# A change to a kernel

A Trainium2 kernel in Tile for eight cores. Each change is traced through the code before it is run; then its result is given, and at the end why.

## The inputs

From the reference program:

~~~python
D_MODEL = 2048
BATCH = 1
SEQ = 1024
DEPTH = 1
N_META = 16
D_ATTN = D_MODEL // 2
D_LRU = D_MODEL // 2
N_HEADS = 8
HEAD_DIM = D_ATTN // (2 * N_HEADS)
V_DIM = 2 * HEAD_DIM
N_LRU_BLOCKS = 8
LRU_BLOCK = D_LRU // N_LRU_BLOCKS
CONV_WIDTH = 4
LRU_C = 8.0
N_BUCKETS = 32
MAX_DISTANCE = 128
Q_BLOCK = 128
NORM_EPS = 1e-6
SUBLN_EPS = 1e-5
D_IN = 4 * D_ATTN + 2 * D_LRU
NEG_INF = -1e30
kernel_name = "hymba_diffattn_rglru_block"
_first_inputs = setup_float32
_narrow_inputs = setup_float32
~~~

The reference program's inputs, by name, type and shape, before any split over the cores:

~~~text
x: bfloat16 [1, 1024, 2048]
meta_tokens: bfloat16 [16, 2048]
rel_bias: bfloat16 [32, 8]
norm_g: bfloat16 [1, 2048]
w_in: bfloat16 [1, 2048, 6144]
conv_w: bfloat16 [1, 4, 1024]
conv_b: bfloat16 [1, 1024]
w_a: bfloat16 [1, 8, 128, 128]
b_a: bfloat16 [1, 1024]
w_x: bfloat16 [1, 8, 128, 128]
b_x: bfloat16 [1, 1024]
lru_lambda: bfloat16 [1, 1024]
lam_q1: bfloat16 [1, 64]
lam_k1: bfloat16 [1, 64]
lam_q2: bfloat16 [1, 64]
lam_k2: bfloat16 [1, 64]
subln_g: bfloat16 [1, 128]
w_out: bfloat16 [1, 2048, 2048]
final_g: bfloat16 [2048]
~~~

## The kernel

This version passes the check below.

~~~python
import math
import numpy as np
from concourse import mybir
import concourse.bass as bass
from concourse.masks import make_identity
BF = mybir.dt.bfloat16
F32 = mybir.dt.float32
ACT = mybir.ActivationFunctionType
ALU = mybir.AluOpType
AX = mybir.AxisListType
G = [list(range(8))]
W8 = ("core_a", "core_b", "hbm")
D = 2048
KT = 16
NM = 16
NT = 8
def input_shard_spec():
    return {
        "rel_bias": (None, W8),
        "conv_w": (None, None, W8),
        "conv_b": (None, W8),
        "b_a": (None, W8),
        "b_x": (None, W8),
        "lru_lambda": (None, W8),
        "w_a": (None, W8, None, None),
        "w_x": (None, W8, None, None),
        "w_out": (None, None, W8),
        "final_g": (W8,),
    }
def buckets():
    d = np.arange(128)
    big = 16 + (np.log(np.maximum(d, 1).astype(np.float32) / np.float32(16)) / np.float32(math.log(8.0)) * np.float32(16)).astype(np.int32)
    return np.where(d < 16, d, np.minimum(big, 31))
def kernel(tc, ins, outs):
    nc = tc.nc
    out = outs[0]
    x = ins["x"][0]
    from contextlib import ExitStack
    es = ExitStack()
    with es:
        cst = es.enter_context(tc.sbuf_pool(name="cst", bufs=1))
        wk = es.enter_context(tc.sbuf_pool(name="wk", bufs=2))
        ps = es.enter_context(tc.psum_pool(name="ps", bufs=4))
        att_all = [cst.tile([128, 8, 128], BF, name=f"att_all{j}") for j in range(NT)]
        CH = [(0, 2), (2, 5), (5, 8)]
        rec_all = [cst.tile([128, 8, (b - a) * 128], BF, name=f"rec_all{i}") for i, (a, b) in enumerate(CH)]
        z_all = [cst.tile([128, 8, 129], F32, name=f"z_all{j}") for j in range(NT)]
        cc = es.enter_context(tc.collective(replica_groups=G, shared_outs=[t[:] for t in att_all + rec_all + z_all], sems=19))
        sems = list(cc.sems)
        def allgather(dst, src):
            s = sems.pop()
            inc = cc.remote_dma_broadcast_einops(dst[:], src, remote_sem=s, repeat="R p f -> S p R f")
            cc.wait_inc(s, inc, acquire=[dst[:]])
        es.enter_context(tc.manual_schedule(engines={mybir.EngineType.PE, mybir.EngineType.SP, mybir.EngineType.Pool}))
        ident = cst.tile([128, 128], BF, name="ident")
        make_identity(nc, ident[:])
        identf = cst.tile([128, 128], F32, name="identf")
        make_identity(nc, identf[:])
        anti = cst.tile([128, 128], BF, name="anti")
        nc.gpsimd.memset(anti[:], 0.0)
        nc.gpsimd.affine_select(out=anti[:], in_=anti[:], compare_op=ALU.not_equal, fill=1.0, base=-127,
                                pattern=[[1, 128]], channel_multiplier=1)
        ones = cst.tile([128, 128], F32, name="ones")
        nc.vector.memset(ones[:], 1.0)
        mhalf = cst.tile([128, 1], F32, name="mhalf")
        nc.vector.memset(mhalf[:], -0.5)
        xts = {}
        def load_x(j):
            t = wk.tile([128, D], BF, name="xt", bufs=5)
            nc.sync.dma_start(out=t[:], in_=x[j * 128:(j + 1) * 128, :])
            xts[j] = t
        wt = cst.tile([128, KT, 6, 128], BF, name="wt")
        wv = ins["w_in"][0].rearrange("(k p) (s c) -> p k s c", p=128, s=6)
        def load_w(s):
            nc.sync.dma_start(out=wt[:, :, s, :], in_=wv[:, :, s, bass.ds(pid * 128, 128)])
        pr = cst.tile([24, 128], BF, name="pr")
        xm = wk.tile([128, D], BF, name="xt", bufs=5)
        lams = cst.tile([128, 4, 64], BF, name="lams")
        rb_row = cst.tile([1, 32], BF, name="rb_row")
        wa = cst.tile([128, 2, 128], BF, name="wa")
        nc.scalar.dma_start(out=xm[0:NM, :], in_=ins["meta_tokens"][:, :])
        nc.scalar.dma_start(out=pr[0:16, :], in_=ins["norm_g"][0].rearrange("(k p) -> k p", p=128))
        nc.scalar.dma_start(out=rb_row[:], in_=ins["rel_bias"][:, :].rearrange("a b -> b a"))
        load_x(0)
        load_x(1)
        pid = nc.sync.partition_id()
        load_w(1)
        load_w(0)
        load_x(2)
        load_x(3)
        load_x(4)
        load_w(2)
        load_w(3)
        load_w(4)
        load_w(5)
        nc.gpsimd.dma_start(out=pr[16:20, :], in_=ins["conv_w"][0])
        for i, n in enumerate(["conv_b", "b_a", "b_x", "lru_lambda"]):
            nc.gpsimd.dma_start(out=pr[20 + i:21 + i, :], in_=ins[n][:, :])
        nc.gpsimd.dma_start(out=wa[:, 0, :], in_=ins["w_a"][0, 0])
        nc.gpsimd.dma_start(out=wa[:, 1, :], in_=ins["w_x"][0, 0])
        sg_row = cst.tile([1, 128], BF, name="sg_row")
        nc.sync.dma_start(out=sg_row[:], in_=ins["subln_g"][:, :])
        for i, n in enumerate(["lam_q1", "lam_k1", "lam_q2", "lam_k2"]):
            nc.sync.dma_start(out=lams[:, i, :], in_=ins[n][0].partition_broadcast(128))
        rb = cst.tile([1, 32], F32, name="rb")
        nc.gpsimd.tensor_copy(rb[:], rb_row[:])
        nc.gpsimd.tensor_scalar(rb[:], rb[:], rb[:, 31:32], None, ALU.subtract)
        rtab = cst.tile([1, 367], BF, name="rtab")
        nc.gpsimd.memset(rtab[:], 0.0)
        nc.gpsimd.memset(rtab[:, 240:367], -1e30)
        bk = buckets()
        for bi in range(31):
            ds_ = np.nonzero(bk == bi)[0]
            lo, hi = 239 - int(ds_[-1]), 240 - int(ds_[0])
            nc.gpsimd.tensor_copy(rtab[:, lo:hi], rb[:, bi:bi + 1].to_broadcast([1, hi - lo]))
        bwin = cst.tile([128, 240], BF, name="bwin")
        rsrc = rtab[:]
        nc.gpsimd.dma_start(out=bwin[:], in_=bass.AP(rsrc.tensor, rsrc.offset, [[rsrc.ap[0][0], 1], [1, 128], [1, 240]]))
        prg = ps.tile([128, 16], BF, name="bk")
        nc.tensor.transpose(prg[:], pr[0:16, :], ident[0:16, 0:16])
        gcol = cst.tile([128, KT], F32, name="gcol")
        nc.vector.tensor_copy(gcol[:], prg[:])
        def fold_g(s, ns=1, eng=None):
            for k in range(KT):
                w_ = wt[:, k, s:s + ns, :]
                (eng or nc.vector).tensor_scalar(w_, w_, gcol[:, k:k + 1], None, ALU.mult)
        hT = cst.tile([128, KT, 1040], BF, name="hT")
        rs = cst.tile([128, NT + 1, 4], F32, name="rs")
        RB = cst.tile([128, 1040], F32, name="RB")
        junk = cst.tile([128, D // 2], BF, name="junk")
        def transp(src, n, col, early):
            for g in range(2):
                tp = ps.tile([128, 8, 128], BF, name="bk") if not early else ps.tile([128, 16, 128], BF, name="s", bufs=2)
                for i in range(8):
                    k = g * 8 + i
                    nc.tensor.transpose(tp[:, i, 0:n], src[0:n, k * 128:(k + 1) * 128], ident[0:n, 0:n])
                dst = hT[:, g * 8:(g + 1) * 8, col:col + n]
                if g == 0:
                    nc.scalar.copy(dst, tp[:, 0:8, 0:n])
                else:
                    nc.vector.tensor_copy(dst, tp[:, 0:8, 0:n])
        dgs = {}
        def stats(src, n, i):
            ss, r = rs[0:n, i, 0:1], rs[0:n, i, 1:2]
            for q in range(2):
                sc, acc = src[0:n, q * 1024:(q + 1) * 1024], rs[0:n, i, 2 + q:3 + q]
                nc.scalar.activation(junk[0:n, :], sc, ACT.Square, accum_out=acc)
            nc.vector.tensor_tensor(ss, rs[0:n, i, 2:3], rs[0:n, i, 3:4], ALU.add)
            nc.vector.tensor_scalar(ss, ss, 1.0 / D, 1e-6, ALU.mult, ALU.add)
            yield 2
            nc.gpsimd.tensor_tensor(r, ss, mhalf[0:n, :], ALU.pow)
            nc.vector.tensor_scalar(rs[0:n, i, 2:3], r, 0.5, None, ALU.mult)
            dg = wk.tile([128, 128], F32, name="dg", bufs=3)
            nc.vector.tensor_scalar(dg[0:n, 0:n], identf[0:n, 0:n], r, None, ALU.mult)
            dgs[i] = dg
        def rowb(n, i, col):
            dg = dgs[i]
            bp = ps.tile([128, n], F32, name="bk")
            nc.tensor.matmul(bp[:], lhsT=ones[0:n, :], rhs=dg[0:n, 0:n], start=True, stop=True)
            nc.scalar.copy(RB[:, col:col + n], bp[:])
        kT = cst.tile([128, 1040], BF, name="kT")
        qT = cst.tile([128, 1024], BF, name="qT")
        V = cst.tile([128, NT, 128], BF, name="V")
        Vm = cst.tile([NM, 128], BF, name="Vm")
        SG = cst.tile([128, NT, 128], BF, name="SG")
        uT = cst.tile([128, 3 + 1040], BF, name="uT")
        nc.vector.memset(uT[:, 0:3], 0.0)
        def proj_T(s, c0, n, evac, pre=None):
            p = ps.tile([128, n], F32, name="bk")
            for k in range(KT):
                nc.tensor.matmul(p[:], lhsT=wt[:, k, s, :], rhs=hT[:, k, c0:c0 + n], start=k == 0, stop=k == KT - 1)
                if k == 7:
                    yield
            if pre:
                pre()
            evac(p)
        def proj_vg(j):
            p = ps.tile([128, 256], F32, name="bk")
            for k in range(KT):
                nc.tensor.matmul(p[:], lhsT=hT[:, k, NM + j * 128:NM + (j + 1) * 128], rhs=wt[:, k, 2:4, :], start=k == 0, stop=k == KT - 1)
            nc.vector.tensor_scalar(V[:, j, :], p[:, 0:128], rs[:, j, 1:2], None, ALU.mult)
            tg = wk.tile([128, 128], F32, name="tg")
            nc.scalar.activation(tg[:], p[:, 128:256], ACT.Tanh, scale=rs[:, j, 2:3])
            nc.vector.scalar_tensor_tensor(SG[:, j, :], tg[:], 1.0, p[:, 128:256], ALU.add, ALU.mult)
        def proj_vmeta():
            p = ps.tile([NM, 128], F32, name="bk")
            for k in range(KT):
                nc.tensor.matmul(p[:], lhsT=hT[:, k, 0:NM], rhs=wt[:, k, 2, :], start=k == 0, stop=k == KT - 1)
            nc.vector.tensor_scalar(Vm[:], p[:], rs[0:NM, NT, 1:2], None, ALU.mult)
        hprev = [None]
        hs, gls = {}, {}
        def lru_a(ci):
            a0, b0 = CH[ci]
            s0 = 0 if ci == 0 else NM + a0 * 128
            s1 = NM + b0 * 128
            n = s1 - s0
            cv = wk.tile([128, 400], F32, name="cv", bufs=1)[:, 0:n]
            cvb = wk.tile([128, 400], BF, name="cvb")[:, 0:n]
            nc.scalar.activation(cv, uT[:, s0:s0 + n], ACT.Identity, scale=cw[0], bias=cb)
            nc.vector.scalar_tensor_tensor(cv, uT[:, s0 + 1:s0 + 1 + n], cw[1], cv, ALU.mult, ALU.add)
            nc.vector.scalar_tensor_tensor(cv, uT[:, s0 + 2:s0 + 2 + n], cw[2], cv, ALU.mult, ALU.add)
            nc.vector.scalar_tensor_tensor(cvb, uT[:, s0 + 3:s0 + 3 + n], cw[3], cv, ALU.mult, ALU.add)
            yield 2
            pa = ps.tile([128, n], F32, name="bk")
            nc.tensor.matmul(pa[:], lhsT=wa[:, 0, :], rhs=cvb, start=True, stop=True)
            px = ps.tile([128, n], F32, name="bk")
            nc.tensor.matmul(px[:], lhsT=wa[:, 1, :], rhs=cvb, start=True, stop=True)
            ta = wk.tile([128, 400], F32, name="ta", bufs=1)[:, 0:n]
            ti = wk.tile([128, 400], F32, name="ti", bufs=1)[:, 0:n]
            nc.scalar.activation(ta, pa[:], ACT.Tanh, scale=0.5, bias=hba)
            nc.scalar.activation(ti, px[:], ACT.Tanh, scale=0.5, bias=hbx)
            a = wk.tile([128, 400], F32, name="a", bufs=1)[:, 0:n]
            nc.scalar.activation(a, ta, ACT.Exp, scale=m4, bias=m4)
            nc.scalar.activation(ta, ta, ACT.Tanh, scale=p4, bias=p4)
            a2 = wk.tile([128, 400], F32, name="cv", bufs=1)[:, 0:n]
            nc.scalar.activation(a2, a, ACT.Square)
            nc.vector.scalar_tensor_tensor(a2, a2, 1.0, ta, ALU.add, ALU.mult)
            nc.scalar.activation(a2, a2, ACT.Sqrt)
            if ci == 0:
                nc.vector.memset(a2[:, 0:1], 1.0)
            nc.vector.scalar_tensor_tensor(ti, ti, 1.0, cvb, ALU.add, ALU.mult)
            nc.vector.scalar_tensor_tensor(ti, ti, 0.5, a2, ALU.mult, ALU.mult)
            h = wk.tile([128, 400], F32, name="hs", bufs=1)[:, 0:n]
            nc.vector.tensor_tensor_scan(h, a, ti, 0.0 if hprev[0] is None else hprev[0], ALU.mult, ALU.add)
            hl = wk.tile([128, 1], F32, name="hl")
            nc.vector.tensor_copy(hl[:], h[:, n - 1:n])
            hprev[0] = hl[:]
            yield 2
            while ci not in gls:
                yield 1
            gl = gls[ci]
            nr = (b0 - a0) * 128
            off = n - nr
            tg = wk.tile([128, 400], BF, name="tgl", bufs=1)[:, 0:nr]
            nc.scalar.activation(tg, gl, ACT.Tanh, scale=0.5)
            nc.vector.scalar_tensor_tensor(tg, tg, 1.0, gl, ALU.add, ALU.mult)
            rc = wk.tile([128, 384], BF, name="rc")[:, 0:nr]
            nc.vector.scalar_tensor_tensor(rc, h[:, off:off + nr], 0.5, tg, ALU.mult, ALU.mult)
            yield 2
            allgather(rec_all[ci], rc)
        def attention(j):
            L = 128 * (j + 1)
            N = L + NM
            split = N > 1024
            S, X = [], []
            for m in range(2):
                S.append(ps.tile([128, 1024], F32, name="s", bufs=2))
                X.append(ps.tile([128, NM], F32, name="bk") if split else None)
            segs = [([S[0][:, c:min(c + 512, N)], S[1][:, c:min(c + 512, N)]], c, min(512, N - c)) for c in range(0, min(N, 1024), 512)]
            if split:
                segs.append(([X[0][:], X[1][:]], 1024, NM))
            wc = max(0, 128 * j - 96)
            win = [(wc, N - wc, 240 - (N - wc))]
            for dst, c, w in segs:
                for m in range(2):
                    pr_ = slice(64 * m, 64 * m + 64)
                    hit = any(max(c, wc) < min(c + w, wc + ww) for wc, ww, _ in win)
                    nc.tensor.matmul(dst[m], lhsT=qT[pr_, j * 128:(j + 1) * 128], rhs=kT[pr_, c:c + w], start=True, stop=not hit)
            for wc, ww, b0 in win:
                for dst, c, w in segs:
                    lo, hi = max(c, wc), min(c + w, wc + ww)
                    if lo >= hi:
                        continue
                    for m in range(2):
                        nc.tensor.matmul(dst[m][:, lo - c:hi - c], lhsT=anti[:], rhs=bwin[:, b0 + lo - wc:b0 + hi - wc],
                                         start=False, stop=True)
            M = min(N, 1024)
            st = wk.tile([128, 16], F32, name="ast", bufs=4)
            E = []
            for m in range(2):
                nm = st[:, m:m + 1]
                nc.vector.reduce_max(nm, S[m][:, 0:M], axis=AX.X, negate=True)
                if split:
                    nc.vector.reduce_max(st[:, 4 + m:5 + m], X[m][:], axis=AX.X, negate=True)
                    nc.vector.tensor_tensor(nm, nm, st[:, 4 + m:5 + m], ALU.min)
                e = wk.tile([128, 1040], BF, name=f"e{m}")
                nc.scalar.activation(e[:, 0:M], S[m][:, 0:M], ACT.Exp, bias=nm, accum_out=st[:, 2 + m:3 + m])
                if split:
                    nc.scalar.activation(e[:, M:N], X[m][:], ACT.Exp, bias=nm, accum_out=st[:, 6 + m:7 + m])
                    nc.vector.tensor_tensor(st[:, 2 + m:3 + m], st[:, 2 + m:3 + m], st[:, 6 + m:7 + m], ALU.add)
                E.append(e)
            l1, l2 = st[:, 2:3], st[:, 3:4]
            nc.vector.reciprocal(st[:, 8:9], l2)
            nc.vector.scalar_tensor_tensor(st[:, 9:10], l1, nlam[:], st[:, 8:9], ALU.mult, ALU.mult)
            nc.vector.scalar_tensor_tensor(st[:, 10:11], l1, 1e-5, l1, ALU.mult, ALU.mult)
            P = E[0]
            nc.vector.tensor_scalar(E[1][:, 0:N], E[1][:, 0:N], st[:, 9:10], None, ALU.mult)
            nc.vector.tensor_tensor(P[:, 0:N], E[1][:, 0:N], E[0][:, 0:N], ALU.add)
            yield 4 if j < 4 else 5
            PT = wk.tile([128, NT, 128], BF, name="PT")
            PTm = wk.tile([NM, 128], BF, name="PTm")
            b = 0
            while b <= j:
                nb = min(4, j + 1 - b)
                tp = ps.tile([128, 4, 128], BF, name="bk")
                for i in range(nb):
                    nc.tensor.transpose(tp[:, i, :], P[:, NM + (b + i) * 128:NM + (b + i + 1) * 128], ident[:])
                if b == 0:
                    nc.scalar.copy(PT[:, b:b + nb, :], tp[:, 0:nb, :])
                else:
                    nc.vector.tensor_copy(PT[:, b:b + nb, :], tp[:, 0:nb, :])
                b += nb
            tp = ps.tile([NM, 128], BF, name="bk")
            nc.tensor.transpose(tp[:], P[:, 0:NM], ident[:])
            nc.vector.tensor_copy(PTm[:], tp[:])
            yield 2
            O = ps.tile([128, 128], F32, name="bk")
            for b in range(j + 1):
                nc.tensor.matmul(O[:], lhsT=PT[:, b, :], rhs=V[:, b, :], start=b == 0, stop=False)
            nc.tensor.matmul(O[:], lhsT=PTm[:], rhs=Vm[:], start=False, stop=True)
            sq = wk.tile([128, 128], BF, name="sq")
            nc.scalar.activation(sq[:], O[:], ACT.Square, accum_out=st[:, 11:12])
            nc.vector.scalar_tensor_tensor(st[:, 12:13], st[:, 11:12], 1.0 / 128, st[:, 10:11], ALU.mult, ALU.add)
            nc.gpsimd.tensor_tensor(st[:, 14:15], st[:, 12:13], mhalf[:], ALU.pow)
            nc.vector.tensor_tensor(st[:, 13:14], st[:, 14:15], rs[:, j, 1:2], ALU.mult)
            an = wk.tile([128, 128], BF, name="an")
            nc.vector.scalar_tensor_tensor(an[:], O[:], st[:, 13:14], SG[:, j, :], ALU.mult, ALU.mult)
            yield 3
            tp = ps.tile([128, 128], BF, name="bk")
            nc.tensor.transpose(tp[:], an[:], ident[:])
            at = wk.tile([128, 128], BF, name="at")
            nc.vector.tensor_scalar(at[:], tp[:], gsub[:], None, ALU.mult)
            yield 1
            allgather(att_all[j], at[:])
        wo = cst.tile([128, KT, 256], BF, name="wo")
        xs = cst.tile([128, NT, 256], BF, name="xs")
        fg = cst.tile([128, 256], BF, name="fg")
        def load_out():
            nc.sync.dma_start(out=wo[:], in_=ins["w_out"][0].rearrange("(k p) c -> p k c", p=128))
            nc.sync.dma_start(out=xs[:], in_=x.rearrange("(t p) d -> p t d", p=128)[:, :, bass.ds(pid * 256, 256)])
            nc.sync.dma_start(out=fg[:], in_=ins["final_g"][:].partition_broadcast(128))
        ops = {}
        def outproj(j):
            ci = [i for i, (a, b) in enumerate(CH) if a <= j < b][0]
            o = (j - CH[ci][0]) * 128
            p = ps.tile([128, 256], F32, name="bk")
            for r in range(8):
                nc.tensor.matmul(p[:], lhsT=rec_all[ci][:, r, o:o + 128], rhs=wo[:, 8 + r, :], start=r == 0, stop=False)
            for r in range(8):
                nc.tensor.matmul(p[:], lhsT=att_all[j][:, r, :], rhs=wo[:, r, :], start=False, stop=r == 7)
            ops[j] = p
        def outpost(j):
            p = ops[j]
            y = wk.tile([128, 256], F32, name="y")
            nc.vector.tensor_tensor(y[:], p[:], xs[:, j, :], ALU.add)
            z = wk.tile([128, 129], F32, name="z")
            sq = wk.tile([128, 256], BF, name="ysq", bufs=1)
            nc.scalar.activation(sq[:], y[:], ACT.Square, accum_out=z[:, 128:129])
            nc.vector.tensor_tensor(z[:, 0:128].bitcast(BF), y[:], fg[:], ALU.mult)
            allgather(z_all[j], z[:])
        def final(j):
            st = wk.tile([128, 2], F32, name="fst")
            zf = z_all[j][:]
            nc.vector.reduce_sum(st[:, 0:1], zf[:, :, 128], axis=AX.X)
            nc.vector.tensor_scalar(st[:, 0:1], st[:, 0:1], 1.0 / D, 1e-6, ALU.mult, ALU.add)
            nc.gpsimd.tensor_tensor(st[:, 1:2], st[:, 0:1], mhalf[:], ALU.pow)
            zz = z_all[j][:].bitcast(BF)[:, :, 0:256]
            nc.vector.tensor_scalar(zz, zz, st[:, 1:2], None, ALU.mult)
            nc.sync.dma_start(out=out[0, j * 128:(j + 1) * 128, :].rearrange("p (r c) -> p r c", r=8), in_=zz)
        secs = []
        def tick():
            for e in list(secs):
                e[1] -= 1
                if e[1] <= 0:
                    try:
                        e[1] = next(e[0]) or 1
                    except StopIteration:
                        secs.remove(e)
        def begin(gen, key):
            secs.append([gen, next(gen) or 1, key])
        def need(key):
            while any(e[2] == key for e in secs):
                tick()
        def unit(gen):
            for _ in gen:
                tick()
            tick()
        def cols(ci, meta):
            a, b = CH[ci]
            return (0 if ci == 0 and meta else NM + a * 128), NM + b * 128
        def X(j):
            if j not in xts:
                load_x(j)
            transp(xts[j], 128, NM + j * 128, j < 3)
            tick()
        def ST(j):
            begin(stats(xts[j], 128, j), ('s', j))
        def RBS(ci):
            for j in range(*CH[ci]):
                need(('s', j))
            if ci == 0:
                need(('s', NT))
                rowb(NM, NT, 0)
            for j in range(*CH[ci]):
                rowb(128, j, NM + j * 128)
        def U(ci):
            p0, p1 = cols(ci, True)
            unit(proj_T(4, p0, p1 - p0, lambda p: nc.vector.tensor_tensor(uT[:, 3 + p0:3 + p1], p[:], RB[:, p0:p1], ALU.mult)))
            begin(lru_a(ci), ('l', ci))
        def GL(ci):
            c0, c1 = cols(ci, False)
            gl = wk.tile([128, 384], BF, name="gl", bufs=1)[:, 0:c1 - c0]
            gls[ci] = gl
            unit(proj_T(5, c0, c1 - c0, lambda p: nc.vector.tensor_tensor(gl, p[:], RB[:, c0:c1], ALU.mult)))
        def K(ci):
            p0, p1 = cols(ci, True)
            unit(proj_T(1, p0, p1 - p0, lambda p: nc.vector.tensor_tensor(kT[:, p0:p1], p[:], RB[:, p0:p1], ALU.mult), lambda: RBS(ci)))
        def Q(ci):
            c0, c1 = cols(ci, False)
            unit(proj_T(0, c0, c1 - c0, lambda p: nc.vector.scalar_tensor_tensor(
                qT[:, c0 - NM:c1 - NM], p[:], 0.125, RB[:, c0:c1], ALU.mult, ALU.mult)))
        def VG(j):
            proj_vg(j)
            tick()
        def A(j):
            begin(attention(j), ('a', j))
        def opgen(j):
            yield 1
            outpost(j)
            yield 2
            final(j)
        def OP(j):
            need(('a', j))
            need(('l', [i for i, (a, b) in enumerate(CH) if a <= j < b][0]))
            outproj(j)
            begin(opgen(j), ('o', j))
            tick()
        transp(xm, NM, 0, True)
        begin(stats(xm, NM, NT), ('s', NT))
        X(0)
        X(1)
        ST(0)
        fold_g(0, 2)
        ST(1)
        K(0)
        X(2)
        Q(0)
        X(3)
        ST(2)
        X(4)
        ST(3)
        ST(4)
        prp = ps.tile([128, 24], BF, name="bk")
        nc.tensor.transpose(prp[:], pr[:], ident[0:24, 0:24])
        prm = cst.tile([128, 24], F32, name="prm")
        nc.vector.tensor_copy(prm[:], prp[:])
        cw = [prm[:, 16 + i:17 + i] for i in range(4)]
        cb = prm[:, 20:21]
        hb = cst.tile([128, 2], F32, name="hb")
        nc.vector.tensor_scalar(hb[:], prm[:, 21:23], 0.5, None, ALU.mult)
        hba, hbx = hb[:, 0:1], hb[:, 1:2]
        sp = cst.tile([128, 4], F32, name="sp")
        nl = prm[:, 23:24]
        nc.vector.scalar_tensor_tensor(sp[:, 0:1], nl, -1.0, nl, ALU.mult, ALU.max)
        nc.scalar.activation(sp[:, 1:2], sp[:, 0:1], ACT.Exp, scale=-1.0)
        nc.scalar.activation(sp[:, 2:3], sp[:, 1:2], ACT.Ln, bias=1.0)
        nc.vector.tensor_scalar(sp[:, 3:4], nl, -1.0, 0.0, ALU.mult, ALU.max)
        sp4 = cst.tile([128, 2], F32, name="sp4")
        nc.vector.scalar_tensor_tensor(sp4[:, 0:1], sp[:, 2:3], 1.0, sp[:, 3:4], ALU.mult, ALU.add)
        nc.vector.tensor_scalar(sp4[:, 1:2], sp4[:, 0:1], -4.0, None, ALU.mult)
        nc.vector.tensor_scalar(sp4[:, 0:1], sp4[:, 0:1], 4.0, None, ALU.mult)
        p4, m4 = sp4[:, 0:1], sp4[:, 1:2]
        fold_g(2, 2)
        K(1)
        Q(1)
        sgp = ps.tile([128, 1], BF, name="bk")
        nc.tensor.transpose(sgp[:], sg_row[:], ident[0:1, 0:1])
        gsub = cst.tile([128, 1], F32, name="gsub")
        nc.vector.tensor_scalar(gsub[:], sgp[:], 0.4, None, ALU.mult)
        lt = wk.tile([128, 2, 64], F32, name="cv", bufs=1)
        ls = cst.tile([128, 4], F32, name="ls")
        nlam = cst.tile([128, 1], F32, name="nlam")
        for i in range(2):
            nc.vector.tensor_tensor(lt[:, i, :], lams[:, 2 * i, :], lams[:, 2 * i + 1, :], ALU.mult)
        nc.vector.reduce_sum(ls[:, 0:2], lt[:], axis=AX.X)
        nc.scalar.activation(ls[:, 2:4], ls[:, 0:2], ACT.Exp)
        nc.vector.scalar_tensor_tensor(nlam[:], ls[:, 3:4], -0.2, ls[:, 2:3], ALU.add, ALU.subtract)
        proj_vmeta()
        VG(0)
        A(0)
        VG(1)
        load_x(5)
        load_x(6)
        load_x(7)
        load_out()
        VG(2)
        fold_g(4, 2)
        VG(3)
        A(1)
        VG(4)
        X(5)
        ST(5)
        A(2)
        X(6)
        ST(6)
        X(7)
        ST(7)
        K(2)
        Q(2)
        A(3)
        U(0)
        GL(0)
        A(4)
        VG(5)
        U(1)
        A(5)
        VG(6)
        GL(1)
        VG(7)
        A(6)
        U(2)
        GL(2)
        A(7)
        for j in range(8):
            OP(j)
        while secs:
            tick()
~~~

## The check

Each version is built for the chip and then run in the instruction-level simulator with its race detector on. The run must end, and the outputs must be finite and agree with the reference within bounds. A version can fail by a data race, a semaphore race, a deadlock, NaN or inf, wrong values, a read of memory that it has not written, or a refusal by the build. The simulator fills memory that was never written with NaN and refuses most reads of bytes that still belong to an earlier tile. Tile gives a tile its slot at its first write; tiles of one tag take their slots in the order in which the code first writes them, while other ready work may be reordered; a deadlock over slots is found when the kernel is built.

## Change 1, to the kernel above

~~~diff
--- before.py
+++ after.py
@@ -47,11 +47,18 @@
         z_all = [cst.tile([128, 8, 129], F32, name=f"z_all{j}") for j in range(NT)]
         cc = es.enter_context(tc.collective(replica_groups=G, shared_outs=[t[:] for t in att_all + rec_all + z_all], sems=19))
         sems = list(cc.sems)
+        clock = [0.0]
+        def mm(out, lhsT, rhs, start, stop):
+            clock[0] += max(0.07, rhs.shape[-1] * 0.000514)
+            nc.tensor.matmul(out, lhsT=lhsT, rhs=rhs, start=start, stop=stop)
+        def tr(out, in_, idn):
+            clock[0] += 0.08
+            nc.tensor.transpose(out, in_, idn)
         def allgather(dst, src):
             s = sems.pop()
             inc = cc.remote_dma_broadcast_einops(dst[:], src, remote_sem=s, repeat="R p f -> S p R f")
             cc.wait_inc(s, inc, acquire=[dst[:]])
-        es.enter_context(tc.manual_schedule(engines={mybir.EngineType.PE, mybir.EngineType.SP, mybir.EngineType.Pool}))
+        es.enter_context(tc.manual_schedule())
         ident = cst.tile([128, 128], BF, name="ident")
         make_identity(nc, ident[:])
         identf = cst.tile([128, 128], F32, name="identf")
@@ -75,7 +82,7 @@
             nc.sync.dma_start(out=wt[:, :, s, :], in_=wv[:, :, s, bass.ds(pid * 128, 128)])
         pr = cst.tile([24, 128], BF, name="pr")
         xm = wk.tile([128, D], BF, name="xt", bufs=5)
-        lams = cst.tile([128, 4, 64], BF, name="lams")
+        lams = wk.tile([128, 4, 64], BF, name="ta", bufs=1)
         rb_row = cst.tile([1, 32], BF, name="rb_row")
         wa = cst.tile([128, 2, 128], BF, name="wa")
         nc.scalar.dma_start(out=xm[0:NM, :], in_=ins["meta_tokens"][:, :])
@@ -117,7 +124,7 @@
         rsrc = rtab[:]
         nc.gpsimd.dma_start(out=bwin[:], in_=bass.AP(rsrc.tensor, rsrc.offset, [[rsrc.ap[0][0], 1], [1, 128], [1, 240]]))
         prg = ps.tile([128, 16], BF, name="bk")
-        nc.tensor.transpose(prg[:], pr[0:16, :], ident[0:16, 0:16])
+        tr(prg[:], pr[0:16, :], ident[0:16, 0:16])
         gcol = cst.tile([128, KT], F32, name="gcol")
         nc.vector.tensor_copy(gcol[:], prg[:])
         def fold_g(s, ns=1, eng=None):
@@ -133,7 +140,7 @@
                 tp = ps.tile([128, 8, 128], BF, name="bk") if not early else ps.tile([128, 16, 128], BF, name="s", bufs=2)
                 for i in range(8):
                     k = g * 8 + i
-                    nc.tensor.transpose(tp[:, i, 0:n], src[0:n, k * 128:(k + 1) * 128], ident[0:n, 0:n])
+                    tr(tp[:, i, 0:n], src[0:n, k * 128:(k + 1) * 128], ident[0:n, 0:n])
                 dst = hT[:, g * 8:(g + 1) * 8, col:col + n]
                 if g == 0:
                     nc.scalar.copy(dst, tp[:, 0:8, 0:n])
@@ -145,31 +152,32 @@
             for q in range(2):
                 sc, acc = src[0:n, q * 1024:(q + 1) * 1024], rs[0:n, i, 2 + q:3 + q]
                 nc.scalar.activation(junk[0:n, :], sc, ACT.Square, accum_out=acc)
+            yield 2.5
             nc.vector.tensor_tensor(ss, rs[0:n, i, 2:3], rs[0:n, i, 3:4], ALU.add)
             nc.vector.tensor_scalar(ss, ss, 1.0 / D, 1e-6, ALU.mult, ALU.add)
-            yield 2
+            yield 0.3
             nc.gpsimd.tensor_tensor(r, ss, mhalf[0:n, :], ALU.pow)
-            nc.vector.tensor_scalar(rs[0:n, i, 2:3], r, 0.5, None, ALU.mult)
+            yield 1.0
             dg = wk.tile([128, 128], F32, name="dg", bufs=3)
             nc.vector.tensor_scalar(dg[0:n, 0:n], identf[0:n, 0:n], r, None, ALU.mult)
             dgs[i] = dg
         def rowb(n, i, col):
             dg = dgs[i]
             bp = ps.tile([128, n], F32, name="bk")
-            nc.tensor.matmul(bp[:], lhsT=ones[0:n, :], rhs=dg[0:n, 0:n], start=True, stop=True)
+            mm(bp[:], lhsT=ones[0:n, :], rhs=dg[0:n, 0:n], start=True, stop=True)
             nc.scalar.copy(RB[:, col:col + n], bp[:])
         kT = cst.tile([128, 1040], BF, name="kT")
         qT = cst.tile([128, 1024], BF, name="qT")
-        V = cst.tile([128, NT, 128], BF, name="V")
+        VG2 = cst.tile([128, NT, 2, 128], BF, name="VG2")
         Vm = cst.tile([NM, 128], BF, name="Vm")
-        SG = cst.tile([128, NT, 128], BF, name="SG")
+        glT = cst.tile([128, 1024], BF, name="glT")
         uT = cst.tile([128, 3 + 1040], BF, name="uT")
         nc.vector.memset(uT[:, 0:3], 0.0)
-        def proj_T(s, c0, n, evac, pre=None):
+        def projT(s, c0, n, evac, pre=None):
             p = ps.tile([128, n], F32, name="bk")
             for k in range(KT):
-                nc.tensor.matmul(p[:], lhsT=wt[:, k, s, :], rhs=hT[:, k, c0:c0 + n], start=k == 0, stop=k == KT - 1)
-                if k == 7:
+                mm(p[:], lhsT=wt[:, k, s, :], rhs=hT[:, k, c0:c0 + n], start=k == 0, stop=k == KT - 1)
+                if k % 4 == 3 and k < KT - 1:
                     yield
             if pre:
                 pre()
@@ -177,66 +185,78 @@
         def proj_vg(j):
             p = ps.tile([128, 256], F32, name="bk")
             for k in range(KT):
-                nc.tensor.matmul(p[:], lhsT=hT[:, k, NM + j * 128:NM + (j + 1) * 128], rhs=wt[:, k, 2:4, :], start=k == 0, stop=k == KT - 1)
-            nc.vector.tensor_scalar(V[:, j, :], p[:, 0:128], rs[:, j, 1:2], None, ALU.mult)
-            tg = wk.tile([128, 128], F32, name="tg")
-            nc.scalar.activation(tg[:], p[:, 128:256], ACT.Tanh, scale=rs[:, j, 2:3])
-            nc.vector.scalar_tensor_tensor(SG[:, j, :], tg[:], 1.0, p[:, 128:256], ALU.add, ALU.mult)
+                mm(p[:], lhsT=hT[:, k, NM + j * 128:NM + (j + 1) * 128], rhs=wt[:, k, 2:4, :], start=k == 0, stop=k == KT - 1)
+                if k % 8 == 7 and k < KT - 1:
+                    yield
+            nc.vector.tensor_scalar(VG2[:, j, :, :], p[:], rs[:, j, 1:2], None, ALU.mult)
+            tg = wk.tile([128, 128], BF, name="tg")
+            nc.scalar.activation(tg[:], VG2[:, j, 1, :], ACT.Tanh, scale=0.5)
+            nc.vector.scalar_tensor_tensor(VG2[:, j, 1, :], tg[:], 1.0, VG2[:, j, 1, :], ALU.add, ALU.mult)
         def proj_vmeta():
             p = ps.tile([NM, 128], F32, name="bk")
             for k in range(KT):
-                nc.tensor.matmul(p[:], lhsT=hT[:, k, 0:NM], rhs=wt[:, k, 2, :], start=k == 0, stop=k == KT - 1)
+                mm(p[:], lhsT=hT[:, k, 0:NM], rhs=wt[:, k, 2, :], start=k == 0, stop=k == KT - 1)
             nc.vector.tensor_scalar(Vm[:], p[:], rs[0:NM, NT, 1:2], None, ALU.mult)
         hprev = [None]
         hs, gls = {}, {}
         def lru_a(ci):
             a0, b0 = CH[ci]
+            yield 0.5
+            while any(e[2] == ('l', ci - 1) for e in secs):
+                yield 0.5
             s0 = 0 if ci == 0 else NM + a0 * 128
             s1 = NM + b0 * 128
             n = s1 - s0
             cv = wk.tile([128, 400], F32, name="cv", bufs=1)[:, 0:n]
             cvb = wk.tile([128, 400], BF, name="cvb")[:, 0:n]
             nc.scalar.activation(cv, uT[:, s0:s0 + n], ACT.Identity, scale=cw[0], bias=cb)
+            yield 0.9
             nc.vector.scalar_tensor_tensor(cv, uT[:, s0 + 1:s0 + 1 + n], cw[1], cv, ALU.mult, ALU.add)
             nc.vector.scalar_tensor_tensor(cv, uT[:, s0 + 2:s0 + 2 + n], cw[2], cv, ALU.mult, ALU.add)
+            yield 1.2
             nc.vector.scalar_tensor_tensor(cvb, uT[:, s0 + 3:s0 + 3 + n], cw[3], cv, ALU.mult, ALU.add)
-            yield 2
+            yield 0.8
             pa = ps.tile([128, n], F32, name="bk")
-            nc.tensor.matmul(pa[:], lhsT=wa[:, 0, :], rhs=cvb, start=True, stop=True)
+            mm(pa[:], lhsT=wa[:, 0, :], rhs=cvb, start=True, stop=True)
             px = ps.tile([128, n], F32, name="bk")
-            nc.tensor.matmul(px[:], lhsT=wa[:, 1, :], rhs=cvb, start=True, stop=True)
+            mm(px[:], lhsT=wa[:, 1, :], rhs=cvb, start=True, stop=True)
+            yield 0.4
             ta = wk.tile([128, 400], F32, name="ta", bufs=1)[:, 0:n]
             ti = wk.tile([128, 400], F32, name="ti", bufs=1)[:, 0:n]
             nc.scalar.activation(ta, pa[:], ACT.Tanh, scale=0.5, bias=hba)
             nc.scalar.activation(ti, px[:], ACT.Tanh, scale=0.5, bias=hbx)
+            yield 1.0
             a = wk.tile([128, 400], F32, name="a", bufs=1)[:, 0:n]
             nc.scalar.activation(a, ta, ACT.Exp, scale=m4, bias=m4)
             nc.scalar.activation(ta, ta, ACT.Tanh, scale=p4, bias=p4)
-            a2 = wk.tile([128, 400], F32, name="cv", bufs=1)[:, 0:n]
-            nc.scalar.activation(a2, a, ACT.Square)
-            nc.vector.scalar_tensor_tensor(a2, a2, 1.0, ta, ALU.add, ALU.mult)
-            nc.scalar.activation(a2, a2, ACT.Sqrt)
-            if ci == 0:
-                nc.vector.memset(a2[:, 0:1], 1.0)
             nc.vector.scalar_tensor_tensor(ti, ti, 1.0, cvb, ALU.add, ALU.mult)
-            nc.vector.scalar_tensor_tensor(ti, ti, 0.5, a2, ALU.mult, ALU.mult)
-            h = wk.tile([128, 400], F32, name="hs", bufs=1)[:, 0:n]
-            nc.vector.tensor_tensor_scan(h, a, ti, 0.0 if hprev[0] is None else hprev[0], ALU.mult, ALU.add)
-            hl = wk.tile([128, 1], F32, name="hl")
-            nc.vector.tensor_copy(hl[:], h[:, n - 1:n])
-            hprev[0] = hl[:]
-            yield 2
+            yield 1.0
             while ci not in gls:
-                yield 1
+                yield 0.5
             gl = gls[ci]
             nr = (b0 - a0) * 128
             off = n - nr
             tg = wk.tile([128, 400], BF, name="tgl", bufs=1)[:, 0:nr]
             nc.scalar.activation(tg, gl, ACT.Tanh, scale=0.5)
+            a2 = wk.tile([128, 400], F32, name="cv", bufs=1)[:, 0:n]
+            nc.vector.tensor_tensor(a2, a, a, ALU.mult)
+            nc.vector.scalar_tensor_tensor(a2, a2, 1.0, ta, ALU.add, ALU.mult)
+            yield 1.2
+            nc.scalar.activation(a2, a2, ACT.Sqrt)
             nc.vector.scalar_tensor_tensor(tg, tg, 1.0, gl, ALU.add, ALU.mult)
+            yield 2.0
+            if ci == 0:
+                nc.vector.memset(a2[:, 0:1], 1.0)
+            nc.vector.scalar_tensor_tensor(ti, ti, 0.5, a2, ALU.mult, ALU.mult)
+            h = wk.tile([128, 400], F32, name="hs", bufs=1)[:, 0:n]
+            nc.vector.tensor_tensor_scan(h, a, ti, 0.0 if hprev[0] is None else hprev[0], ALU.mult, ALU.add)
+            yield 1.0
+            hl = wk.tile([128, 1], F32, name="hl")
+            nc.vector.tensor_copy(hl[:], h[:, n - 1:n])
+            hprev[0] = hl[:]
             rc = wk.tile([128, 384], BF, name="rc")[:, 0:nr]
             nc.vector.scalar_tensor_tensor(rc, h[:, off:off + nr], 0.5, tg, ALU.mult, ALU.mult)
-            yield 2
+            yield 0.9
             allgather(rec_all[ci], rc)
         def attention(j):
             L = 128 * (j + 1)
@@ -255,38 +275,46 @@
                 for m in range(2):
                     pr_ = slice(64 * m, 64 * m + 64)
                     hit = any(max(c, wc) < min(c + w, wc + ww) for wc, ww, _ in win)
-                    nc.tensor.matmul(dst[m], lhsT=qT[pr_, j * 128:(j + 1) * 128], rhs=kT[pr_, c:c + w], start=True, stop=not hit)
+                    mm(dst[m], lhsT=qT[pr_, j * 128:(j + 1) * 128], rhs=kT[pr_, c:c + w], start=True, stop=not hit)
             for wc, ww, b0 in win:
                 for dst, c, w in segs:
                     lo, hi = max(c, wc), min(c + w, wc + ww)
                     if lo >= hi:
                         continue
                     for m in range(2):
-                        nc.tensor.matmul(dst[m][:, lo - c:hi - c], lhsT=anti[:], rhs=bwin[:, b0 + lo - wc:b0 + hi - wc],
+                        mm(dst[m][:, lo - c:hi - c], lhsT=anti[:], rhs=bwin[:, b0 + lo - wc:b0 + hi - wc],
                                          start=False, stop=True)
+            yield 0.3
             M = min(N, 1024)
+            f = N / 1040
             st = wk.tile([128, 16], F32, name="ast", bufs=4)
-            E = []
+            E = [wk.tile([128, 1040], BF, name=f"e{m}") for m in range(2)]
             for m in range(2):
                 nm = st[:, m:m + 1]
                 nc.vector.reduce_max(nm, S[m][:, 0:M], axis=AX.X, negate=True)
                 if split:
                     nc.vector.reduce_max(st[:, 4 + m:5 + m], X[m][:], axis=AX.X, negate=True)
                     nc.vector.tensor_tensor(nm, nm, st[:, 4 + m:5 + m], ALU.min)
-                e = wk.tile([128, 1040], BF, name=f"e{m}")
+                if m == 0:
+                    yield 0.2 + 1.1 * f
+            for m in range(2):
+                nm = st[:, m:m + 1]
+                e = E[m]
                 nc.scalar.activation(e[:, 0:M], S[m][:, 0:M], ACT.Exp, bias=nm, accum_out=st[:, 2 + m:3 + m])
                 if split:
                     nc.scalar.activation(e[:, M:N], X[m][:], ACT.Exp, bias=nm, accum_out=st[:, 6 + m:7 + m])
+            yield 0.9 + 2.2 * f
+            if split:
+                for m in range(2):
                     nc.vector.tensor_tensor(st[:, 2 + m:3 + m], st[:, 2 + m:3 + m], st[:, 6 + m:7 + m], ALU.add)
-                E.append(e)
             l1, l2 = st[:, 2:3], st[:, 3:4]
             nc.vector.reciprocal(st[:, 8:9], l2)
             nc.vector.scalar_tensor_tensor(st[:, 9:10], l1, nlam[:], st[:, 8:9], ALU.mult, ALU.mult)
-            nc.vector.scalar_tensor_tensor(st[:, 10:11], l1, 1e-5, l1, ALU.mult, ALU.mult)
             P = E[0]
             nc.vector.tensor_scalar(E[1][:, 0:N], E[1][:, 0:N], st[:, 9:10], None, ALU.mult)
             nc.vector.tensor_tensor(P[:, 0:N], E[1][:, 0:N], E[0][:, 0:N], ALU.add)
-            yield 4 if j < 4 else 5
+            nc.vector.scalar_tensor_tensor(st[:, 10:11], l1, 1e-5, l1, ALU.mult, ALU.mult)
+            yield 0.9 + 1.0 * f
             PT = wk.tile([128, NT, 128], BF, name="PT")
             PTm = wk.tile([NM, 128], BF, name="PTm")
             b = 0
@@ -294,33 +322,36 @@
                 nb = min(4, j + 1 - b)
                 tp = ps.tile([128, 4, 128], BF, name="bk")
                 for i in range(nb):
-                    nc.tensor.transpose(tp[:, i, :], P[:, NM + (b + i) * 128:NM + (b + i + 1) * 128], ident[:])
+                    tr(tp[:, i, :], P[:, NM + (b + i) * 128:NM + (b + i + 1) * 128], ident[:])
                 if b == 0:
                     nc.scalar.copy(PT[:, b:b + nb, :], tp[:, 0:nb, :])
                 else:
                     nc.vector.tensor_copy(PT[:, b:b + nb, :], tp[:, 0:nb, :])
                 b += nb
             tp = ps.tile([NM, 128], BF, name="bk")
-            nc.tensor.transpose(tp[:], P[:, 0:NM], ident[:])
+            tr(tp[:], P[:, 0:NM], ident[:])
             nc.vector.tensor_copy(PTm[:], tp[:])
-            yield 2
+            yield 1.0
             O = ps.tile([128, 128], F32, name="bk")
             for b in range(j + 1):
-                nc.tensor.matmul(O[:], lhsT=PT[:, b, :], rhs=V[:, b, :], start=b == 0, stop=False)
-            nc.tensor.matmul(O[:], lhsT=PTm[:], rhs=Vm[:], start=False, stop=True)
+                mm(O[:], lhsT=PT[:, b, :], rhs=VG2[:, b, 0, :], start=b == 0, stop=False)
+            mm(O[:], lhsT=PTm[:], rhs=Vm[:], start=False, stop=True)
+            yield 0.3
             sq = wk.tile([128, 128], BF, name="sq")
             nc.scalar.activation(sq[:], O[:], ACT.Square, accum_out=st[:, 11:12])
+            yield 0.6
             nc.vector.scalar_tensor_tensor(st[:, 12:13], st[:, 11:12], 1.0 / 128, st[:, 10:11], ALU.mult, ALU.add)
-            nc.gpsimd.tensor_tensor(st[:, 14:15], st[:, 12:13], mhalf[:], ALU.pow)
-            nc.vector.tensor_tensor(st[:, 13:14], st[:, 14:15], rs[:, j, 1:2], ALU.mult)
+            nc.gpsimd.tensor_tensor(st[:, 13:14], st[:, 12:13], mhalf[:], ALU.pow)
+            yield 1.2
             an = wk.tile([128, 128], BF, name="an")
-            nc.vector.scalar_tensor_tensor(an[:], O[:], st[:, 13:14], SG[:, j, :], ALU.mult, ALU.mult)
-            yield 3
+            nc.vector.scalar_tensor_tensor(an[:], O[:], st[:, 13:14], VG2[:, j, 1, :], ALU.mult, ALU.mult)
+            yield 0.7
             tp = ps.tile([128, 128], BF, name="bk")
-            nc.tensor.transpose(tp[:], an[:], ident[:])
+            tr(tp[:], an[:], ident[:])
+            yield 0.4
             at = wk.tile([128, 128], BF, name="at")
             nc.vector.tensor_scalar(at[:], tp[:], gsub[:], None, ALU.mult)
-            yield 1
+            yield 0.5
             allgather(att_all[j], at[:])
         wo = cst.tile([128, KT, 256], BF, name="wo")
         xs = cst.tile([128, NT, 256], BF, name="xs")
@@ -335,9 +366,9 @@
             o = (j - CH[ci][0]) * 128
             p = ps.tile([128, 256], F32, name="bk")
             for r in range(8):
-                nc.tensor.matmul(p[:], lhsT=rec_all[ci][:, r, o:o + 128], rhs=wo[:, 8 + r, :], start=r == 0, stop=False)
+                mm(p[:], lhsT=rec_all[ci][:, r, o:o + 128], rhs=wo[:, 8 + r, :], start=r == 0, stop=False)
             for r in range(8):
-                nc.tensor.matmul(p[:], lhsT=att_all[j][:, r, :], rhs=wo[:, r, :], start=False, stop=r == 7)
+                mm(p[:], lhsT=att_all[j][:, r, :], rhs=wo[:, r, :], start=False, stop=r == 7)
             ops[j] = p
         def outpost(j):
             p = ops[j]
@@ -347,6 +378,7 @@
             sq = wk.tile([128, 256], BF, name="ysq", bufs=1)
             nc.scalar.activation(sq[:], y[:], ACT.Square, accum_out=z[:, 128:129])
             nc.vector.tensor_tensor(z[:, 0:128].bitcast(BF), y[:], fg[:], ALU.mult)
+            yield 1.2
             allgather(z_all[j], z[:])
         def final(j):
             st = wk.tile([128, 2], F32, name="fst")
@@ -354,23 +386,27 @@
             nc.vector.reduce_sum(st[:, 0:1], zf[:, :, 128], axis=AX.X)
             nc.vector.tensor_scalar(st[:, 0:1], st[:, 0:1], 1.0 / D, 1e-6, ALU.mult, ALU.add)
             nc.gpsimd.tensor_tensor(st[:, 1:2], st[:, 0:1], mhalf[:], ALU.pow)
+            yield 1.0
             zz = z_all[j][:].bitcast(BF)[:, :, 0:256]
             nc.vector.tensor_scalar(zz, zz, st[:, 1:2], None, ALU.mult)
             nc.sync.dma_start(out=out[0, j * 128:(j + 1) * 128, :].rearrange("p (r c) -> p r c", r=8), in_=zz)
         secs = []
         def tick():
             for e in list(secs):
-                e[1] -= 1
-                if e[1] <= 0:
+                while e[1] <= clock[0]:
                     try:
-                        e[1] = next(e[0]) or 1
+                        e[1] = clock[0] + next(e[0])
                     except StopIteration:
                         secs.remove(e)
+                        break
+        def skip():
+            clock[0] = max(clock[0], min(e[1] for e in secs))
+            tick()
         def begin(gen, key):
-            secs.append([gen, next(gen) or 1, key])
+            secs.append([gen, clock[0] + next(gen), key])
         def need(key):
             while any(e[2] == key for e in secs):
-                tick()
+                skip()
         def unit(gen):
             for _ in gen:
                 tick()
@@ -395,30 +431,29 @@
                 rowb(128, j, NM + j * 128)
         def U(ci):
             p0, p1 = cols(ci, True)
-            unit(proj_T(4, p0, p1 - p0, lambda p: nc.vector.tensor_tensor(uT[:, 3 + p0:3 + p1], p[:], RB[:, p0:p1], ALU.mult)))
+            unit(projT(4, p0, p1 - p0, lambda p: nc.vector.tensor_tensor(uT[:, 3 + p0:3 + p1], p[:], RB[:, p0:p1], ALU.mult)))
             begin(lru_a(ci), ('l', ci))
         def GL(ci):
             c0, c1 = cols(ci, False)
-            gl = wk.tile([128, 384], BF, name="gl", bufs=1)[:, 0:c1 - c0]
+            gl = glT[:, c0 - NM:c1 - NM]
             gls[ci] = gl
-            unit(proj_T(5, c0, c1 - c0, lambda p: nc.vector.tensor_tensor(gl, p[:], RB[:, c0:c1], ALU.mult)))
+            unit(projT(5, c0, c1 - c0, lambda p: nc.vector.tensor_tensor(gl, p[:], RB[:, c0:c1], ALU.mult)))
         def K(ci):
             p0, p1 = cols(ci, True)
-            unit(proj_T(1, p0, p1 - p0, lambda p: nc.vector.tensor_tensor(kT[:, p0:p1], p[:], RB[:, p0:p1], ALU.mult), lambda: RBS(ci)))
+            unit(projT(1, p0, p1 - p0, lambda p: nc.vector.tensor_tensor(kT[:, p0:p1], p[:], RB[:, p0:p1], ALU.mult), lambda: RBS(ci)))
         def Q(ci):
             c0, c1 = cols(ci, False)
-            unit(proj_T(0, c0, c1 - c0, lambda p: nc.vector.scalar_tensor_tensor(
+            unit(projT(0, c0, c1 - c0, lambda p: nc.vector.scalar_tensor_tensor(
                 qT[:, c0 - NM:c1 - NM], p[:], 0.125, RB[:, c0:c1], ALU.mult, ALU.mult)))
         def VG(j):
-            proj_vg(j)
-            tick()
+            unit(proj_vg(j))
         def A(j):
             begin(attention(j), ('a', j))
         def opgen(j):
-            yield 1
-            outpost(j)
-            yield 2
-            final(j)
+            yield 0.3
+            yield from outpost(j)
+            yield 3.5
+            yield from final(j)
         def OP(j):
             need(('a', j))
             need(('l', [i for i, (a, b) in enumerate(CH) if a <= j < b][0]))
@@ -441,7 +476,7 @@
         ST(3)
         ST(4)
         prp = ps.tile([128, 24], BF, name="bk")
-        nc.tensor.transpose(prp[:], pr[:], ident[0:24, 0:24])
+        tr(prp[:], pr[:], ident[0:24, 0:24])
         prm = cst.tile([128, 24], F32, name="prm")
         nc.vector.tensor_copy(prm[:], prp[:])
         cw = [prm[:, 16 + i:17 + i] for i in range(4)]
@@ -464,7 +499,7 @@
         K(1)
         Q(1)
         sgp = ps.tile([128, 1], BF, name="bk")
-        nc.tensor.transpose(sgp[:], sg_row[:], ident[0:1, 0:1])
+        tr(sgp[:], sg_row[:], ident[0:1, 0:1])
         gsub = cst.tile([128, 1], F32, name="gsub")
         nc.vector.tensor_scalar(gsub[:], sgp[:], 0.4, None, ALU.mult)
         lt = wk.tile([128, 2, 64], F32, name="cv", bufs=1)
@@ -514,4 +549,4 @@
         for j in range(8):
             OP(j)
         while secs:
-            tick()
+            skip()
~~~

### Trace

1. The diff in order.
   - `clock`, `mm` and `tr` are new; they wrap matmul and transpose and add an estimated time.
   - `tc.manual_schedule()` now has no engine set, so ACT and DVE join PE, SP and Pool.
   - `lams` moves from `cst` to `wk` tag `ta`, bufs=1.
   - `stats` is cut by three yields; its 0.5·r column is dropped.
   - `VG2` [128,8,2,128] replaces `V` and `SG`; `glT` replaces tag `gl`.
   - `projT` yields at k=3, 7, 11; `proj_vg` becomes a generator.
   - `lru_a` waits for its predecessor, and its later operations are reordered.
   - `attention` is cut finely; both `E` tiles are made early.
   - `outpost` and `final` become generators.
   - `tick`, `skip`, `begin` and `need` run on time instead of counts.

2. How does time advance? `e[1] = clock[0] + next(e[0])` reads the clock before the step runs, so a step's own matmuls count toward its delay. In `proj_vg`, `rhs=wt[:, k, 2:4, :]` has `shape[-1]` 128, so each matmul costs 0.07 and VG takes 1.12, with ticks at 0.56 and 1.12. U(1) at n=384 takes 3.16 and ticks every 0.79. An outproj takes 2.1.

3. With all engines in code order, a tile whose slot is freed only by later code on a blocked path would deadlock. Does tag `s` (two slots) suffer this? A(j+1) writes two S tiles, so the pair is safe if A(j)'s two Exp reads precede it in code.
   - A(0): VG(1) ticks at 0.86 (first maximum, next due 1.21) and 1.42 (Exp). A(1) comes after VG(3).
   - A(1) begins at 3.66; ticks at 4.74 and 5.46 emit its maximum and Exp. A(2) follows X(5).
   - A(2) is served by the X(6) and X(7) ticks, A(3) during U(0).
   - A(4): the VG(5) tick sets due 0.89 later, missed by the VG end tick; the first U(1) tick emits Exp. A(5) follows U(1).
   - A(5): VG(6)'s end tick just misses; GL(1) emits Exp, before A(6). A(6) emits it in U(2), before A(7).
   Every pair is free in time.

4. Tag `bk` has four slots, and tiles now live across yields: projection `p`, `O`, `pa`/`px`, the last `tp`, the two `X` tiles at j=7, and outproj `p`. Can five be live?
   - K(2): `p`, O of A(0) and O of A(1) make three. In `RBS(2)` the worst is `p`, O of A(2), the last tp of A(1) and one `bp`: four.
   - U(1), first tick (times set to 0 near A(2)): A(3) writes O at about 20.1, then lru 0 writes pa and px. With `p` that is four. A(4) only emits Exp in that tick. At 21.5 lru 0's Tanh reads free pa and px; A(4) transposes only in VG(6), after O of A(3) is gone.
   - GL(2): lru 1 writes pa/px while `p` and O of A(5) are live, four; A(5)'s `an` in the same tick frees O, and A(6) transposes only later.
   - OP(0): X, X, `p` and A(6)'s transpose tiles one at a time: four. `opgen(0)` is due during that tick and frees p.
   - OP(1): X, X, `p`, O of A(6): four; A(7)'s Exp then frees both X.
   - OP(2) onward: `p` and O of A(7) plus pa/px of lru 2 stay within four.
   The limit is reached, not passed.

5. Other tags. `e0`/`e1` (two): A(7)'s Exp comes after A(5)'s transposes in U(2). `ast` has four and at most three attentions are live. `z` (two): each gather precedes the second-next outpost in list order. `fst` (two): op0 and op1 start in one tick and finish before op2; op2 starts near 59, op3 near 61, op4 near 62.6, each lasting about 1, so at most two. `dg` (three): chunks 0, 1 and 2 make three each, all consumed by `rowb` before the next chunk's stats begin.

6. Tag `xt` has five slots and six early tiles, so `load_x(4)` on SP waits for `xm`. Do its readers need a later SP load? They are the PE transposes and ACT Square from `begin(stats(xm...))`, which need only `ident`, `xm` and free `s` tiles, evacuated by ACT and DVE. DVE's `fold_g(0, 2)` stands later in code and needs loads of slots 1 and 0, issued before `load_x(4)`. No cycle.

7. Is `glT` read before its write? `gls[ci] = gl` is set before the projection is emitted, so `while ci not in gls` could open early. lru 0 reaches it near 24.7, GL(0) having ended at 16.8. lru 1 begins its convolution in U(2), because of the `('l', ci - 1)` wait, after GL(1). lru 2 begins in the OP phase, after GL(2). The order holds by timing.

8. `lams` in tag `ta`: its writes are the four SP loads, its last reads the `lt` products before A(0); lru 0's `ta` comes long after. `cv` is shared by `lt`, `cv` and `a2`: `cvb` is the last read of `cv` before `a2`, and chunks are serial, so `ta`, `ti`, `a`, `hs` and `tgl` never overlap. `hl` is written before the next chunk's scan is created.

9. `VG2` values: column 0 is r·v as before. Column 1 becomes r·g, then (tanh(0.5·r·g)+1)·r·g, which absorbs the old `rs[:, j, 1:2]` multiply; `st[:, 13:14]` is now the bare power. The algebra matches and adds bf16 roundings. Reads: attention j uses blocks up to j, and VG(j) precedes A(j) in all eight cases. `rs[:, j, 1:2]` is written before VG(j), since K(0), K(1), K(2) call `need` on their stats.

10. `tensor_scalar(VG2[:, j, :, :], p[:], ...)` has a [128,2,128] output and a [128,256] input: 256 elements each. Would the build object? The printed lines do not show its shape rule for this instruction. The operands are legal for VectorE: one PSUM input and a bf16 SBUF output. This stays a residual doubt.

11. `st[:, 10:11]` moves after the P addition but before its read. The `a2` square on DVE is legal, and the first-column memset follows Sqrt and precedes its use. GpSimd's `pow` operations touch only SBUF (`rs`, `st`, `mhalf`). The Trainium skill warns that same-engine read-after-write needs a wait; the Tile layer tracks such accesses and supplies it.

12. The collective keeps 8+3+8=19 gathers for 19 semaphores, popped in an order the host program fixes identically on all cores. Each source tile is written before its gather in code.

13. Weighing. The riskiest place is `bk` in U(1) and OP(1), with four of four live; it closes because `nc.scalar.activation(ti, px[:], ...)` and A(7)'s Exp precede the next writes. The shape in step 10 and slot deadlock are the remaining risks. The forecast is a pass.

Verdict before the run: it passes the check (chance of passing: 77 in 100).

### Result

The version passed the check.

## Why change 1 passed

A near version deadlocked:

~~~text
concourse.bass_interp.DeadlockException: Deadlock detected!
Tile gl_1320 (needed by I-1357, InstTensorTensor from kernel.py::439) is waiting for a slot of tag 'gl' (without tag= or offset=, a tile's tag is its name) of pool 'wk' (bufs=1); all of that tag's slots are held by gl_1182.
Tile bk_1402 (needed by I-1403, InstMatmult from kernel.py::56) is waiting for a slot of tag 'bk' (without tag= or offset=, a tile's tag is its name) of pool 'ps' (bufs=4); all of that tag's slots are held by bk_1321, bk_1365, bk_1367, bk_1378.
If the tiles on a line above must be live at the same time, raise bufs= for their tag or give some of them another tag.
[cut]
~~~

From that version to this one:

~~~diff
--- before.py
+++ after.py
@@ -83,5 +83,5 @@
         pr = cst.tile([24, 128], BF, name="pr")
         xm = wk.tile([128, D], BF, name="xt", bufs=5)
-        lams = cst.tile([128, 4, 64], BF, name="lams")
+        lams = wk.tile([128, 4, 64], BF, name="ta", bufs=1)
         rb_row = cst.tile([1, 32], BF, name="rb_row")
         wa = cst.tile([128, 2, 128], BF, name="wa")
@@ -171,4 +171,5 @@
         VG2 = cst.tile([128, NT, 2, 128], BF, name="VG2")
         Vm = cst.tile([NM, 128], BF, name="Vm")
+        glT = cst.tile([128, 1024], BF, name="glT")
         uT = cst.tile([128, 3 + 1040], BF, name="uT")
         nc.vector.memset(uT[:, 0:3], 0.0)
@@ -435,5 +436,5 @@
         def GL(ci):
             c0, c1 = cols(ci, False)
-            gl = wk.tile([128, 384], BF, name="gl", bufs=1)[:, 0:c1 - c0]
+            gl = glT[:, c0 - NM:c1 - NM]
             gls[ci] = gl
             unit(projT(5, c0, c1 - c0, lambda p: nc.vector.tensor_tensor(gl, p[:], RB[:, c0:c1], ALU.mult)))
~~~

With `tc.manual_schedule()`, DVE too follows code order, and a slot is freed only after its old tile's last read. The dangerous pair is the gate buffers of chunks 1 and 2. `while any(e[2] == ('l', ci - 1) for e in secs)` holds `lru_a(1)` until `lru_a(0)` ends, so by a hand recount its convolution starts in U(2). It still has not read its gate when GL(2) writes the next one.

In the near version both gates used tag `gl`, bufs=1. The DVE write I-1357 into gl_1320 waited for gl_1182, which is chunk 1's gate by the same recount: both reads of chunk 0's gate are emitted before GL(1)'s write. That gate's reads, an ACT Tanh and the DVE product `(tg, tg, 1.0, gl, ...)`, come later in the code; the DVE read stands behind the blocked write. The `bk` line is likely downstream: bk_1321 is GL(2)'s projection, and bk_1365 and bk_1367 are A(7)'s two `X` tiles, whose `reduce_max` sits on the same blocked DVE.

Here `gl = glT[:, c0 - NM:c1 - NM]` gives columns 0:256, 256:640 and 640:1024 of one permanent tile. No slot has to return, and `bk` drains. The other differing line, which moves `lams` to tag `ta`, touches neither tag of the message. The slot rule comes from the section on the check, the pair from the message, the order from the code.

The trace in hindsight. The outcome was right, but the decisive hazard was left unclosed. Step 7 touched it: "lru 1 begins its convolution in U(2)" is correct by recount, and it means that chunk 1's gate is unread when GL(2) writes. The step asked only whether `glT` is read before it is written, not whether the next gate would overwrite or wait for the last one; the disjoint columns answer that.

Step 13 named `bk` as the riskiest place. Its count of four of four survives, but in the near version the `bk` stall likely follows from the blocked `gl` write. The pass settles for the builder and simulator step 10's shape doubt and step 4's slot count. Nothing was run on a chip.

To carry over. When a change puts every engine in code order and delays a consumer generator, check for each bufs=1 tag that the old tile's last read is emitted before the next tile's first write; disjoint columns of a permanent tile remove that need.
